# A change to a kernel

A Trainium2 kernel in raw Bass. Each change is traced through the code before it is run; then its result is given, and at the end why.

## The inputs

From the reference program:

~~~python
D_MODEL = 1024
BATCH = 1
SEQ = 512
DEPTH = 2
N_HEADS = 4
HEAD_DIM = D_MODEL // N_HEADS
BLOCK = 128
D_FF = 2816
N_EXPERTS = 8
TOP_K = 2
D_FF_EXPERT = D_FF // 4
PLE_DIM = 256
N_A = DEPTH // 2
N_B = DEPTH - N_A
N_DENSE = (DEPTH + 1) // 2
N_MOE = DEPTH // 2
DEEPNORM_ALPHA = (2.0 * DEPTH) ** 0.25
DEEPNORM_BETA = (8.0 * DEPTH) ** -0.25
FORGET_BIAS_INIT = 2.0
LN_EPS = 1e-5
kernel_name = "yoco_stickbreak_fox_moe_deepnorm"
_drawn_inputs = setup_inputs
def setup_inputs(seed: int = 0) -> dict:
    key = jax.random.key(seed)
    ks = jax.random.split(key, 20)
    d = D_MODEL
    f32 = jnp.float32
    sd = d ** -0.5
    beta = DEEPNORM_BETA
    nrm = lambda k, shape: jax.random.normal(k, shape, f32)
    x = nrm(ks[0], (BATCH, SEQ, d))
    p = nrm(ks[1], (DEPTH, BATCH, SEQ, PLE_DIM))
    qkv_col_scale = jnp.concatenate([jnp.ones((2 * d,), f32), jnp.full((d,), beta, f32)])
    a_w_qkv = nrm(ks[2], (N_A, d, 3 * d)) * sd * qkv_col_scale
    a_w_o = nrm(ks[3], (N_A, d, d)) * sd * beta
    kvf_col_scale = jnp.concatenate([jnp.ones((d,), f32), jnp.full((d,), beta, f32),
                                     jnp.ones((N_HEADS,), f32)])
    kvf_w = nrm(ks[4], (d, 2 * d + N_HEADS)) * sd * kvf_col_scale
    kvf_b_f = FORGET_BIAS_INIT + 0.1 * nrm(ks[5], (N_HEADS,))
    b_w_q = nrm(ks[6], (N_B, d, d)) * sd
    b_w_o = nrm(ks[7], (N_B, d, d)) * sd * beta
    ffn_w_gu = nrm(ks[8], (N_DENSE, d, 2 * D_FF)) * sd
    ffn_w_down = nrm(ks[9], (N_DENSE, D_FF, d)) * (D_FF ** -0.5) * beta
    moe_w_router = nrm(ks[10], (N_MOE, d, N_EXPERTS)) * sd
    moe_w_gu = nrm(ks[11], (N_MOE, N_EXPERTS, d, 2 * D_FF_EXPERT)) * sd
    moe_w_down = nrm(ks[12], (N_MOE, N_EXPERTS, D_FF_EXPERT, d)) * (D_FF_EXPERT ** -0.5) * beta
    ple_w_proj = nrm(ks[13], (DEPTH, PLE_DIM, d)) * (PLE_DIM ** -0.5) * beta
    ple_w_gate = nrm(ks[14], (DEPTH, d, d)) * sd
    ln_g = 1.0 + 0.02 * nrm(ks[15], (DEPTH, 2, d))
    ln_b = 0.02 * nrm(ks[16], (DEPTH, 2, d))
    return {"x": x, "p": p, "a_w_qkv": a_w_qkv, "a_w_o": a_w_o,
            "kvf_w": kvf_w, "kvf_b_f": kvf_b_f, "b_w_q": b_w_q, "b_w_o": b_w_o,
            "ffn_w_gu": ffn_w_gu, "ffn_w_down": ffn_w_down,
            "moe_w_router": moe_w_router, "moe_w_gu": moe_w_gu, "moe_w_down": moe_w_down,
            "ple_w_proj": ple_w_proj, "ple_w_gate": ple_w_gate,
            "ln_g": ln_g, "ln_b": ln_b}
def setup_inputs(seed=0):
    import zlib
    import numpy as np
    out = dict(_drawn_inputs(seed))
    spreads = {}
    factors = {'kvf_b_f': 64.0}
    for name, (base, spread) in spreads.items():
        noise = np.random.default_rng([zlib.crc32(name.encode()), seed]).standard_normal(out[name].shape)
        drawn = base * np.exp(spread * noise) if base else spread * noise
        out[name] = jnp.asarray(drawn.astype(out[name].dtype))
    for name, factor in factors.items():
        out[name] = (out[name] * factor).astype(out[name].dtype)
    return out
~~~

## The kernel

This version passes the check below. Parts that the changes do not touch are left out, as marked.

~~~python
from contextlib import ExitStack
import concourse.bass as bass
from concourse import mybir
F32 = mybir.dt.float32
R32 = mybir.dt.float32r
U32 = mybir.dt.uint32
I32 = mybir.dt.int32
ACT = mybir.ActivationFunctionType
ALU = mybir.AluOpType
AX = mybir.AxisListType
P = 128
SEQ = 512
D = 1024
KD = D // P
TT = SEQ // P
H = 4
DH = D // H
DT = DH // P
FF = 2816
# ... lines 20 to 26 stand in the diff
KP = PD // P
DEPTH = 2
ALPHA = (2.0 * DEPTH) ** 0.25
SCALE = 1.0 / float(DH) ** 0.5
EPS = 1e-5
NEG = -1e30
# ... lines 33 to 38 stand in the diff
TRI = sum(WID)
PHASES = [
# ... lines 41 to 47 stand in the diff
for _n, (_name, _count, _size) in enumerate(PHASES):
    BASE[_name], SIZE[_name], COUNT[_name] = _at, _size, _count
    NEXT_SIZE[_name] = PHASES[_n + 1][2] if _n + 1 < len(PHASES) else 0
    _at += _count
CHUNKS = _at
assert all(b % RAW == 0 for b in BASE.values())
SLOT_TILES = (NE + 1) * TT
# ... lines 55 to 65 left out
def share(t, n):
    return 1 if t < n - 1 else TT - n + 1
# ... lines 68 to 89 left out
def build(nc, x, p, a_w_qkv, a_w_o, kvf_w, kvf_b_f, b_w_q, b_w_o, ffn_w_gu, ffn_w_down,
          moe_w_router, moe_w_gu, moe_w_down, ple_w_proj, ple_w_gate, ln_g, ln_b, out):
    with ExitStack() as ctx:
        base = (nc.sbuf_base + 63) // 64 * 64
        place = [base]
        def at(name, shape, dt, offset):
            return nc.alloc_sbuf_tensor_at(name, shape, dt, offset=offset)
# ... lines 97 to 107 left out
        x_hi = sb("x_hi", [P, KD, SEQ], R32)
        x_lo = sb("x_lo", [P, KD, SEQ], R32)
        raw = [sb(f"raw{i}", [P, CH]) for i in range(RAW)]
        w_hi = [sb(f"w_hi{i}", [P, CH], R32) for i in range(SPLIT)]
        w_lo = [sb(f"w_lo{i}", [P, CH], R32) for i in range(SPLIT)]
        ident = sb("ident", [P, P])
# ... lines 114 to 154 left out
        store_i = sb("store_i", [P, TT], I32)
        place_i = sb("place_i", [P, SLOT_TILES], I32)
        token_i = sb("token_i", [P, SLOT_TILES], I32)
        G = (place[0] + 63) // 64 * 64
# ... lines 159 to 165 stand in the diff
        k_lo = at("k_lo", [P, KD, SEQ], R32, G + 48 * KB)
        v_hi = at("v_hi", [P, TT, D], R32, G + 64 * KB)
        v_lo = at("v_lo", [P, TT, D], R32, G + 80 * KB)
        h_hi = at("h_hi", [P, KF, SEQ], R32, G)
# ... lines 170 to 191 stand in the diff
        wk = lambda name, shape, dt, o: at(name, shape, dt, work0 + o)
        ln_a = wk("ln_a", [P, TRI], F32, 0)
        sp = wk("sp", [P, TRI], F32, 5 * KB)
        sp_hi = wk("sp_hi", [P, TRI], R32, 10 * KB)
        sp_lo = wk("sp_lo", [P, TRI], R32, 15 * KB)
# ... lines 197 to 204 left out
        WB = [(m + 1) * P for m in range(TT)]
        OB = [sum(WB[:m]) for m in range(TT)]
        bank = [ctx.enter_context(nc.psum_tensor(f"bank{i}", [P, 512], F32)) for i in range(8)]
# ... lines 208 to 210 left out
        raw_loaded = [sem(f"raw_loaded{i}") for i in range(RAW)]
        last_loaded = [sem(f"last_loaded{i}") for i in range(2)]
# ... lines 213 to 217 left out
        hi_ready = sem("hi_ready")
        lo_ready = sem("lo_ready")
        chunk_done = sem("chunk_done")
# ... lines 221 to 228 left out
        turned_hi = sem("turned_hi")
        turned_lo = sem("turned_lo")
# ... lines 231 to 296 left out
        silu_ready = sem("silu_ready")
        he_ready = sem("he_ready")
        he_turned = sem("he_turned")
        het_hi_ready = sem("het_hi_ready")
        het_ready = sem("het_ready")
        banks_out = sem("banks_out")
        y_stored = sem("y_stored")
# ... lines 304 to 314 left out
        def flat(slot, k, n):
            return raw[slot][:, 0:k * n].rearrange("p (k n) -> p k n", k=k)
# ... lines 317 to 320 left out
        def _(sp_eng):
# ... lines 322 to 334 left out
            def v_step(w, col0):
                wv = w.rearrange("(g k p) n -> g p k n", p=P, g=2)
                def step(q, i, j, last):
                    slot_free(q, j)
                    sp_eng.dma_start(flat(j, 4, 256), wv[j % 2][:, :, bass.ds(col0 + (2 * i + j // 2) * 256, 256)]
                                     ).then_inc(raw_loaded[j], 16)
                return step
            def gu_step(q, i, j, last):
                slot_free(q, j)
                sp_eng.dma_start(flat(j, KD, P), cols(ffn_w_gu[0], (2 * i + j // 2) * P + (j % 2) * FF)
                                 ).then_inc(raw_loaded[j], 16)
            def down_step(q, i, j, last):
                wd = ffn_w_down[0].rearrange("(g k p) n -> g p k n", p=P, g=2)
                slot_free(q, j)
                sp_eng.dma_start(flat(j, KF // 2, P), wd[j % 2][:, :, bass.ds((2 * i + j // 2) * P, P)]
                                 ).then_inc(raw_loaded[j], 16)
            def load_small():
                sp_eng.dma_start(w_f[:, :, :], cols(kvf_w, 2 * D, H)).then_inc(small_loaded, 16)
                sp_eng.dma_start(w_r[:, :, :], cols(moe_w_router[0], 0, NE)).then_inc(small_loaded, 16)
                sp_eng.dma_start(b_f[:, :], kvf_b_f.rearrange("(a h) -> a h", a=1).to_broadcast([P, H])).then_inc(small_loaded, 16)
            def load_p(layer):
                if layer:
                    sp_eng.wait_ge(turned, KD + KP + 1)
                sp_eng.dma_start(p_tok[:, :, :], p[layer].rearrange("b (t p) d -> (b p) t d", p=P)).then_inc(p_loaded, 16)
# ... lines 359 to 370 left out
            quads(sp_eng, "k1", from_cols(kvf_w, 0))
            quads(sp_eng, "v1", v_step(kvf_w, D))
            quads(sp_eng, "o1", from_cols(b_w_o[0], 0))
            quads(sp_eng, "proj1", from_cols(ple_w_proj[1], 0, KP, 256))
            q0 = BASE["moe"] // RAW
# ... lines 376 to 385 stand in the diff
                    slot_free(q0 + 3 * e + 2, c)
                    src = moe_w_down[0][bass.ds(e, 1), r0:r0 + full * P, col:col + 512]
                    sp_eng.dma_start(flat(c, 3, 512)[:, 0:full, :], src.rearrange("e (k p) n -> p (e k) n", p=P)
                                     ).then_inc(raw_loaded[c], 16)
                    if c % 2:
                        src = moe_w_down[0][bass.ds(e, 1), (KE - 1) * P:FE, col:col + 512]
                        sp_eng.dma_start(raw[c][0:FE_LAST, 1024:1536], src.rearrange("e p n -> (e p) n")
                                         ).then_inc(last_loaded[c // 2], 16)
            quads(sp_eng, "gate1", from_cols(ple_w_gate[1], 0))
            for t in range(TT):
                sp_eng.wait_ge(final_dve, t + 1)
                sp_eng.wait_ge(final_act, t + 1)
                sp_eng.dma_start(out.rearrange("b (t p) d -> (b p) t d", p=P)[:, t, :], o_tok[:, t, :]).then_inc(out_stored, 16)
            sp_eng.wait_ge(out_stored, 16 * TT)
        @block.gpsimd
        def _(pool):
            fills = [(ident, 0.0), (ones, 1.0), (mean_f, 1.0 / D), (neg_incl_f, -1.0), (cum, 1.0), (keep, 1.0),
                     (floor_a, 0.0), (clip_b, BIG)]
            for t, v in fills:
                last = pool.memset(t[:, :], v)
            last.then_inc(built, 1)
# ... lines 407 to 413 left out
            for t, op, fill, mult, step in cuts:
                pool.affine_select(out=t[:, :], in_=t[:, :], pattern=[[step, P]], compare_op=op, fill=fill,
                                   base=0, channel_multiplier=mult).then_inc(built, 1)
# ... lines 417 to 427 left out
            pool.dma_start(by_slot, list_rows[:, :]).then_inc(list_cleared, 16)
            pool.wait_ge(rows_copied, TT)
            pool.dma_start(x_dram.rearrange("(t p) d -> p t d", p=P), x_rows[:, :, :]).then_inc(y_stored, 16)
# ... lines 431 to 437 left out
            pool.dma_start(list_rows[:, :], by_slot).then_inc(list_loaded, 16)
            pool.wait_ge(list_ready, 1)
            pool.wait_ge(y_stored, 16)
            pool.wait_ge(tiles_ready, 1)
            def gather(e, indexed_to):
                pool.tensor_copy(gather_i[:, :], token_i[:, bass.ds(TT * e, TT)]).then_inc(indexed, 1)
                pool.wait_ge(indexed, indexed_to)
                def body(n):
                    for t in range(n):
                        pool.indirect_dma_start(
                            xg[:, t, :], None, x_dram,
                            bass.IndirectOffsetOnAxis(ap=gather_i[:, t:t + 1], axis=0)
                        ).then_inc(xg_loaded, 16 * share(t, n))
                by_tiles(pool, pool.value_load(tiles_i[0:1, bass.ds(e, 1)], min_val=1, max_val=TT), body)
# ... lines 452 to 463 stand in the diff
                by_tiles(pool, pool.value_load(tiles_i[0:1, bass.ds(e, 1)], min_val=1, max_val=TT), store)
            pool.wait_ge(y_stored, 16 * TT * NE + 16)
            for t in range(TT):
                for c, y in enumerate((y_one, y_two)):
                    r0 = c * SEQ + t * P
                    pool.dma_start(y[:, t, :], y_dram[r0:r0 + P, :]).then_inc(y_loaded[t], 16)
        @block.tensor
        def _(pe):
            def mm3(o, s_hi, s_lo, m_hi, m_lo, start, stop):
                pe.matmul(o, s_hi, m_hi, start=start, stop=False, skip_group_check=True)
                pe.matmul(o, s_hi, m_lo, start=False, stop=False, skip_group_check=True)
                return pe.matmul(o, s_lo, m_hi, start=False, stop=stop, skip_group_check=True)
            def weights(q, j):
                pe.wait_ge(lo_ready, 4 * q + j + 1)
# ... lines 478 to 484 stand in the diff
                        free_of(DRAINED[name] + 4 * i + j - 3)
                    elif j == 0:
# ... lines 487 to 493 stand in the diff
            def values(name):
                def step(q, i, j, last):
                    weights(q, j)
                    if j % 2 == 0:
                        free_of(DRAINED[name] + (0 if i == 0 and j == 0 else 4 * i + j - 2))
                    for t in range(TT):
                        for k in range(4):
                            w, kk = slice(k * 256, (k + 1) * 256), j % 2 * 4 + k
# ... lines 502 to 504 left out
                    mm.then_inc(chunk_done, 1)
                quads(pe, name, step)
            def norm(n):
                pe.wait_ge(drained, DRAINED[("gu", "proj0", "proj1", "gate1")[n]])
# ... lines 509 to 516 left out
            def embed(layer):
                pe.wait_ge(p_loaded, 16 * (layer + 1))
# ... lines 519 to 522 left out
                pe.wait_ge(turned_lo, KD + KP * (layer + 1))
                name = f"proj{layer}"
                def step(q, i, j, last):
                    weights(q, j)
                    free_of(DRAINED[name] + max(0, j - 1))
                    for s in range(2):
# ... lines 529 to 535 stand in the diff
            pe.wait_ge(x_loaded, 16 * TT)
            for k in range(KD):
                if k >= 4:
                    pe.wait_ge(turned_out, k - 3)
# ... lines 540 to 543 left out
            pe.transpose(bank[5][:, 0:64], ln_rows[:, :], ident[0:64, 0:64]).then_inc(turned, 1)
            pe.wait_ge(turned_lo, KD)
            pe.wait_ge(consts, CONSTS)
            pe.wait_ge(turned_out, KD)
            tiles("q0", x_hi, x_lo)
# ... lines 549 to 597 left out
            def down_step(q, i, j, last):
# ... lines 599 to 601 left out
                for k in range(KF // 2):
                    w, kk = slice(k * P, (k + 1) * P), j % 2 * (KF // 2) + k
# ... lines 604 to 707 left out
            def turn_x(e):
                def body(n):
                    pe.wait_ge(xg_loaded, 16 * TT * e + 16 * TT)
                    for t in range(n):
                        if t >= 2:
                            pe.wait_ge(xg_ready, TT * e + t - 1)
                        for k in range(KD):
                            mm = pe.transpose(bank[4 + t % 2 * 2 + k // 4][:, k % 4 * P:(k % 4 + 1) * P],
                                              xg[:, t, k * P:(k + 1) * P], ident[:, :])
# ... lines 717 to 726 stand in the diff
                            pe.wait_ge(banks_out, 8 * e + 4)
                        if c == 2:
                            pe.wait_ge(banks_out, 8 * e + 8)
# ... lines 730 to 773 stand in the diff
            pe.wait_ge(combined, TT)
            for k in range(KD):
                if k >= 4:
                    pe.wait_ge(drained, DRAINED["turn"] + k - 3)
                for t in range(TT):
                    mm = pe.transpose(bank[k % 4][:, t * P:(t + 1) * P], y_one[:, t, k * P:(k + 1) * P], ident[:, :])
# ... lines 780 to 786 stand in the diff
                for k in range(KD):
                    mm = pe.transpose(bank[2 * t + k // 4][:, k % 4 * P:(k % 4 + 1) * P], x_exact[:, k, t * P:(t + 1) * P],
                                      ident[:, :])
                mm.then_inc(final_turned, 1)
        @block.scalar
        def _(act):
            def split_hi(q, j, n, last64=None):
                act.wait_ge(raw_loaded[j], 16 * (q + 1))
                if not isinstance(q, int) or 4 * q + j >= SPLIT:
                    act.wait_ge(chunk_done, 4 * q + j - 1)
                if last64 is None:
                    act.copy(w_hi[j % 2][:, 0:n], raw[j][:, 0:n]).then_inc(hi_ready, 1)
                else:
                    act.wait_ge(last_loaded[j // 2], last64)
                    act.copy(w_hi[j % 2][:, 0:1024], raw[j][:, 0:1024])
                    act.copy(w_hi[j % 2][0:FE_LAST, 1024:1536], raw[j][0:FE_LAST, 1024:1536]).then_inc(hi_ready, 1)
            def ahead(name, q, j, last):
# ... lines 804 to 809 stand in the diff
                    act.wait_ge(chunk_done, 4 * q + j + 1)
                    act.activation(dst[:, 4 * i + j, :], bank[j][:, :], ACT.Copy, scale=scale).then_inc(out_hi, 1)
                quads(act, name, step, peel=True)
            def values_hi(name):
                def step(q, i, j, last):
# ... lines 815 to 817 left out
                    act.wait_ge(chunk_done, 4 * q + j + 1)
# ... lines 819 to 823 left out
            def sum_hi(n, k):
                act.wait_ge(summed, KD * n + k + 1)
                act.copy(x_hi[:, k, :], x_exact[:, k, :]).then_inc(y_hi_ready, 1)
# ... lines 827 to 834 left out
            def norm(n):
                for k in range(KD):
# ... lines 837 to 839 left out
                    act.activation(sq[k % 2][:, :], x_exact[:, k, :], ACT.Square).then_inc(squared, 1)
                act.wait_ge(var_done, KD * (n + 1))
                act.wait_ge(consts, CONSTS)
                act.activation(rstd[:, :], bank[5][:, :], ACT.Sqrt, bias=eps[:, 0:1]).then_inc(std_ready, 1)
                for k in range(KD):
                    g, b = ln_cols[:, n * KD + k:n * KD + k + 1], ln_cols[:, 32 + n * KD + k:33 + n * KD + k]
                    act.wait_ge(normed, KD * n + k + 1)
                    act.activation(x_hi[:, k, :], x_exact[:, k, :], ACT.Identity, bias=b, scale=g)
                    act.activation(x_exact[:, k, :], x_exact[:, k, :], ACT.Identity, bias=b, scale=g).then_inc(affine, 1)
            def embed(layer):
# ... lines 850 to 861 stand in the diff
                if layer == 0:
                    for k in range(KD):
                        act.wait_ge(embedded, k + 1)
                        act.copy(x_hi[:, k, :], x_exact[:, k, :]).then_inc(affine, 1)
            split_hi(0, 0, SIZE["q0"])
            for k in range(KD):
                act.wait_ge(turned_out, k + 1)
                act.copy(x_hi[:, k, :], x_exact[:, k, :]).then_inc(turned_hi, 1)
            tiles_hi("q0", q_hi, SCALE)
# ... lines 871 to 874 left out
            for h in range(H):
# ... lines 876 to 887 left out
                for g, (lo, hi) in enumerate(((OFF[1], TRI), (0, OFF[1]))):
                    act.wait_ge(sp_ready, 2 * h + g + 1)
                    act.copy(sp_hi[:, lo:hi], sp[:, lo:hi]).then_inc(sp_hi_ready, 1)
# ... lines 891 to 936 left out
            def turned_b(h):
                for m in range(TT):
# ... lines 939 to 942 left out
                    src = bank[4 + m % 2][:, 0:WB[m]].rearrange("p (n t) -> p n t", t=P)
                    act.copy(wt_hi[:, 0:m + 1, m * P:(m + 1) * P], src).then_inc(wt_hi_ready, 1)
            for h in range(H):
                exps_b(h)
                turned_b(h)
                for d in range(DT):
                    act.wait_ge(mixed, KD + DT * h + d + 1)
                    act.copy(q_hi[:, DT * h + d, :], bank[6 + d][:, :]).then_inc(mix_hi, 1)
            residual_hi("o1", 2)
            norm(2)
            for t in range(TT):
                act.wait_ge(rows_turned, t + 1)
                act.copy(x_rows[:, t, 0:512], bank[t % 2 * 2][:, :])
                act.copy(x_rows[:, t, 512:1024], bank[t % 2 * 2 + 1][:, :]).then_inc(rows_copied, 1)
# ... lines 957 to 959 left out
            q0 = BASE["moe"] // RAW
# ... lines 961 to 963 left out
            def x_high(e):
                def body(n):
                    for t in range(n):
                        act.wait_ge(xg_turned, TT * e + t + 1)
                        for b in range(2):
                            op = act.copy(x_hi[:, 4 * b:4 * b + 4, t * P:(t + 1) * P],
# ... lines 970 to 1011 stand in the diff
                sum_hi(3, k)
            norm(3)
            gate(1, 3)
            for t in range(TT):
                act.wait_ge(final_turned, t + 1)
                act.copy(o_tok[:, t, 0:512], bank[2 * t][:, :]).then_inc(final_act, 1)
        @block.vector
        def _(dve):
            def minus(dst, a, b):
                return dve.tensor_tensor(dst, a, b, ALU.subtract)
            def split_lo(q, j, n, last64=False):
                dve.wait_ge(hi_ready, 4 * q + j + 1)
                if last64:
                    minus(w_lo[j % 2][:, 0:1024], raw[j][:, 0:1024], w_hi[j % 2][:, 0:1024].bitcast(F32))
                    minus(w_lo[j % 2][0:FE_LAST, 1024:1536], raw[j][0:FE_LAST, 1024:1536],
                          w_hi[j % 2][0:FE_LAST, 1024:1536].bitcast(F32)).then_inc(lo_ready, 1)
                else:
                    minus(w_lo[j % 2][:, 0:n], raw[j][:, 0:n], w_hi[j % 2][:, 0:n].bitcast(F32)).then_inc(lo_ready, 1)
            def ahead(name, q, j, last):
# ... lines 1031 to 1036 stand in the diff
            def tiles_lo(name, hi, lo, scale=1.0):
                def step(q, i, j, last):
                    ahead(name, q, j, last)
                    dve.wait_ge(out_hi, OUT_HI[name] + 4 * i + j + 1)
                    low(lo[:, 4 * i + j, :], bank[j][:, :], hi[:, 4 * i + j, :], scale).then_inc(drained, 1)
# ... lines 1042 to 1054 left out
            def add_residual(n, k, psum):
                dve.scalar_tensor_tensor(out=x_exact[:, k, :], in0=x_exact[:, k, :], scalar=ALPHA, in1=psum,
                                         op0=ALU.mult, op1=ALU.add).then_inc(summed, 1)
                dve.wait_ge(y_hi_ready, KD * n + k + 1)
                return minus(x_lo[:, k, :], x_exact[:, k, :], x_hi[:, k, :].bitcast(F32))
            def residual(name, n):
                def step(q, i, j, last):
                    ahead(name, q, j, last)
                    if name != "down":
                        dve.wait_ge(chunk_done, 4 * q + j + 1)
                        add_residual(n, 4 * i + j, bank[j][:, :]).then_inc(drained, 1)
                    elif j % 2:
                        dve.wait_ge(chunk_done, 4 * q + j + 1)
                        add_residual(n, 2 * i + j // 2, bank[j // 2][:, :]).then_inc(drained, 2)
                quads(dve, name, step, peel=True)
            def norm(n):
                dve.wait_ge(mean_done, n + 1)
                for k in range(KD):
                    minus(x_exact[:, k, :], x_exact[:, k, :], bank[4][:, :]).then_inc(centred, 1)
                dve.wait_ge(std_ready, n + 1)
                dve.reciprocal(rstd[:, :], rstd[:, :]).then_inc(rstd_ready, 1)
                dve.wait_ge(rstd_ready, n + 1)
                dve.wait_ge(squared, KD * (n + 1))
                for k in range(KD):
                    dve.tensor_tensor(x_exact[:, k, :], x_exact[:, k, :], rstd[:, :], ALU.mult).then_inc(normed, 1)
                done = [0, KD, 3 * KD, 4 * KD][n]
                for k in range(KD):
                    dve.wait_ge(affine, done + k + 1)
                    minus(x_lo[:, k, :], x_exact[:, k, :], x_hi[:, k, :].bitcast(F32)).then_inc(x_ready, 1)
            def embed(layer):
# ... lines 1085 to 1091 stand in the diff
                    for s in range(2):
                        op = dve.tensor_copy(proj[:, 2 * j + s, :], bank[j % 2 * 2 + s][:, :])
                    op.then_inc(drained, 1)
                quads(dve, name, step)
# ... lines 1096 to 1102 stand in the diff
                    dve.wait_ge(drained, DRAINED[name] + k + 1)
                    dve.tensor_tensor(x_exact[:, k, :], x_exact[:, k, :], proj[:, k, :], ALU.add).then_inc(embedded, 1)
                quads(dve, name, step)
                if layer == 0:
                    for k in range(KD):
                        dve.wait_ge(affine, 2 * KD + k + 1)
                        minus(x_lo[:, k, :], x_exact[:, k, :], x_hi[:, k, :].bitcast(F32)).then_inc(x_ready, 1)
# ... lines 1110 to 1113 left out
            dve.tensor_copy(neg_incl[:, :], neg_incl_f[:, :]).then_inc(consts, 1)
# ... lines 1115 to 1118 left out
            for k in range(KD):
                dve.wait_ge(turned_hi, k + 1)
                minus(x_lo[:, k, :], x_exact[:, k, :], x_hi[:, k, :].bitcast(F32)).then_inc(turned_lo, 1)
            dve.wait_ge(turned, KD + 1)
            dve.tensor_copy(ln_cols[:, :], bank[5][:, 0:64]).then_inc(consts, 1)
            tiles_lo("q0", q_hi, q_lo, SCALE)
# ... lines 1125 to 1216 left out
            for h in range(H):
                scores_b(h)
                weights_b(h)
                for m in range(TT):
                    s = TT * h + m
                    dve.wait_ge(wt_hi_ready, s + 1)
                    src = bank[4 + m % 2][:, 0:WB[m]].rearrange("p (n t) -> p n t", t=P)
# ... lines 1224 to 1278 left out
            dve.tensor_copy(place_c[:, :], bank[6][:, 0:SLOT_TILES]).then_inc(list_step, 1)
# ... lines 1280 to 1285 left out
            dve.tensor_tensor(past[0][:, :], past[0][:, :], past[1][:, :], ALU.add).then_inc(list_step, 1)
            dve.wait_ge(list_step, 3)
            dve.tensor_tensor(token_i[:, :], past[0][:, :], place_c[:, :], ALU.add).then_inc(list_ready, 1)
            q0 = BASE["moe"] // RAW
# ... lines 1290 to 1293 left out
            def x_low(e):
                def body(n):
                    for t in range(n):
                        dve.wait_ge(xg_hi_ready, TT * e + t + 1)
                        for b in range(2):
                            k, s = slice(4 * b, 4 * b + 4), slice(t * P, (t + 1) * P)
                            op = low(x_lo[:, k, s], bank[4 + t % 2 * 2 + b][:, :].rearrange("p (k t) -> p k t", t=P),
# ... lines 1301 to 1335 stand in the diff
                dve.wait_ge(y_step, t + 1)
                dve.scalar_tensor_tensor(out=y_one[:, t, :], in0=y_two[:, t, :], scalar=g_two[:, t:t + 1],
                                         in1=y_one[:, t, :], op0=ALU.mult, op1=ALU.add).then_inc(combined, 1)
            for k in range(KD):
# ... lines 1340 to 1361 left out
~~~

## The check

Each version is built for the chip and then run in the instruction-level simulator with its race detector on. The run must end, and the outputs must be finite and agree with the reference within bounds. A version can fail by a data race, a semaphore race, a deadlock, NaN or inf, wrong values, a read of memory that it has not written, or a refusal by the build. The simulator fills memory that was never written with NaN and refuses most reads of bytes that still belong to an earlier tile.

## Change 1, to the kernel above

~~~diff
--- before.py
+++ after.py
@@ -20,7 +20,7 @@
 KF = FF // P
 NE = 8
 FE = 704
-FC = FE // 2
+FC = (3 * P, FE - 3 * P)
 KE = -(-FE // P)
 FE_LAST = FE - (KE - 1) * P
 PD = 256
@@ -33,6 +33,7 @@
 BIG = 3e38
 RAW = 4
 SPLIT = 2
+DEEP = 4
 CH = 1536
 WID = [SEQ - n * P for n in range(TT)]
 OFF = [sum(WID[:n]) for n in range(TT)]
@@ -41,7 +42,7 @@
     ("q0", 8, KD * P), ("k0", 8, KD * P), ("v0", 8, 4 * 256), ("o0", 8, KD * P),
     ("gu", 2 * KF, KD * P), ("down", 16, KF // 2 * P), ("proj0", 4, KP * 256), ("gate0", 8, KD * P),
     ("q1", 8, KD * P), ("k1", 8, KD * P), ("v1", 8, 4 * 256), ("o1", 8, KD * P),
-    ("proj1", 4, KP * 256), ("moe", NE * 12, 4 * FC), ("gate1", 8, KD * P),
+    ("proj1", 4, KP * 256), ("moe", NE * 12, 4 * FC[0]), ("gate1", 8, KD * P),
 ]
 BASE, SIZE, COUNT, NEXT_SIZE = {}, {}, {}, {}
 _at = 0
@@ -159,7 +160,7 @@
         KB = 1024
         assert G + 96 * KB <= nc.sbuf_usable_end, (G, nc.sbuf_usable_end)
         x_tok = at("x_tok", [P, TT, D], F32, G)
-        neg_incl_f = at("neg_incl_f", [P, P], F32, G + 92 * KB)
+        neg_incl_f = at("neg_incl_f", [P, P], F32, G + 90 * KB)
         q_hi = at("q_hi", [P, KD, SEQ], R32, G)
         q_lo = at("q_lo", [P, KD, SEQ], R32, G + 16 * KB)
         k_hi = at("k_hi", [P, KD, SEQ], R32, G + 32 * KB)
@@ -170,22 +171,24 @@
         h_lo = at("h_lo", [P, KF, SEQ], R32, G + 44 * KB)
         proj = at("proj", [P, KD, SEQ], F32, G)
         sig = at("sig", [P, KD, SEQ], F32, G + 16 * KB)
-        pt_hi = at("pt_hi", [P, KP, SEQ], R32, G + 88 * KB)
-        pt_lo = at("pt_lo", [P, KP, SEQ], R32, G + 92 * KB)
-        sq = [at(f"sq{i}", [P, SEQ], F32, G + (64 + 2 * i) * KB) for i in range(2)]
-        rstd = at("rstd", [P, SEQ], F32, G + 68 * KB)
+        pt_hi = [at(f"pt_hi{l}", [P, KP, SEQ], R32, G + (88, 28)[l] * KB) for l in range(2)]
+        pt_lo = [at(f"pt_lo{l}", [P, KP, SEQ], R32, G + (92, 32)[l] * KB) for l in range(2)]
+        sq = [at(f"sq{i}", [P, SEQ], F32, G + (58 + 2 * i) * KB) for i in range(2)]
+        rstd = at("rstd", [P, SEQ], F32, G + 62 * KB)
         he = at("he", [P, TT, KE * P], F32, G + 16 * KB)
         het_hi = at("het_hi", [P, KE, SEQ], R32, G + 28 * KB)
         het_lo = at("het_lo", [P, KE, SEQ], R32, G + 40 * KB)
         xg = at("xg", [P, TT, D], F32, G + 52 * KB)
         x_rows = at("x_rows", [P, TT, D], F32, G + 68 * KB)
-        y_tok = at("y_tok", [P, TT, D], F32, G + 68 * KB)
-        sel = at("sel", [P, 2, TT, NE], F32, G + 84 * KB)
-        sel_any = at("sel_any", [P, TT, NE], F32, G + 84 * KB + 256)
-        slot_all = at("slot_all", [P, TT, NE], F32, G + 84 * KB + 384)
-        list_rows = at("list_rows", [SLOT_TILES, P], F32, G + 84 * KB + 512)
-        place_c = at("place_c", [P, SLOT_TILES], F32, G + 85 * KB + 256)
-        past = [at(f"past{i}", [P, SLOT_TILES], F32, G + 85 * KB + 512 + 256 * i) for i in range(2)]
+        y_tok = at("y_tok", [P, TT, D], F32, G + 52 * KB)
+        sel = at("sel", [P, 2, TT, NE], F32, G + 92 * KB)
+        sel_any = at("sel_any", [P, TT, NE], F32, G + 92 * KB + 256)
+        slot_all = at("slot_all", [P, TT, NE], F32, G + 92 * KB + 384)
+        list_rows = at("list_rows", [SLOT_TILES, P], F32, G + 92 * KB + 512)
+        place_c = at("place_c", [P, SLOT_TILES], F32, G + 93 * KB + 256)
+        past = [at(f"past{i}", [P, SLOT_TILES], F32, G + 93 * KB + 512 + 256 * i) for i in range(2)]
+        w_hi += [at(f"w_hi{i}", [P, CH], R32, G + (68 + 12 * (i - SPLIT)) * KB) for i in range(SPLIT, DEEP)]
+        w_lo += [at(f"w_lo{i}", [P, CH], R32, G + (74 + 12 * (i - SPLIT)) * KB) for i in range(SPLIT, DEEP)]
         y_one = at("y_one", [P, TT, D], F32, G + 16 * KB)
         y_two = at("y_two", [P, TT, D], F32, G + 32 * KB)
         o_tok = at("o_tok", [P, TT, D], F32, G)
@@ -376,10 +379,10 @@
             with sp_eng.Fori(0, NE) as e:
                 for c in range(8):
                     half, up, kh = c // 4, c // 2 % 2, c % 2
-                    col = up * FE + half * FC
-                    src = moe_w_gu[0][bass.ds(e, 1), kh * 4 * P:(kh + 1) * 4 * P, col:col + FC]
+                    col = up * FE + half * FC[0]
+                    src = moe_w_gu[0][bass.ds(e, 1), kh * 4 * P:(kh + 1) * 4 * P, col:col + FC[half]]
                     slot_free(q0 + 3 * e + c // RAW, c % RAW)
-                    sp_eng.dma_start(flat(c % RAW, 4, FC), src.rearrange("e (k p) n -> p (e k) n", p=P)
+                    sp_eng.dma_start(flat(c % RAW, 4, FC[half]), src.rearrange("e (k p) n -> p (e k) n", p=P)
                                      ).then_inc(raw_loaded[c % RAW], 16)
                 for c in range(4):
                     full, r0, col = (3, 2)[c % 2], c % 2 * 3 * P, c // 2 * 512
@@ -452,12 +455,12 @@
             gather(0, 1)
             with pool.Fori(0, NE) as e:
                 pool.wait_ge(xg_turned, TT * e + TT)
+                pool.wait_ge(y_stored, 16 * TT * e + 16)
                 gather(e + 1, 2 * e + 2)
                 def store(n):
                     for t in range(n):
                         pool.indirect_dma_start(y_dram, bass.IndirectOffsetOnAxis(ap=store_i[:, t:t + 1], axis=0),
                                                 y_tok[:, t, :], None).then_inc(y_stored, 16 * share(t, n))
-                pool.wait_ge(y_stored, 16 * TT * e + 16)
                 pool.tensor_copy(store_i[:, :], place_i[:, bass.ds(TT * e, TT)]).then_inc(indexed, 1)
                 pool.wait_ge(indexed, 2 * e + 3)
                 pool.wait_ge(banks_out, 8 * e + 16)
@@ -478,7 +481,7 @@
             def free_of(value):
                 if not isinstance(value, int) or value > 0:
                     pe.wait_ge(drained, value)
-            def tiles(name, m_hi, m_lo, ahead=0):
+            def tiles(name, m_hi, m_lo, ahead=0, slots=SPLIT):
                 def step(q, i, j, last):
                     weights(q, j)
                     if not isinstance(i, int) or i or ahead:
@@ -487,7 +490,7 @@
                         free_of(DRAINED[name])
                     for k in range(KD):
                         w = slice(k * P, (k + 1) * P)
-                        mm = mm3(bank[j][:, :], w_hi[j % 2][:, w], w_lo[j % 2][:, w], m_hi[:, k, :], m_lo[:, k, :],
+                        mm = mm3(bank[j][:, :], w_hi[j % slots][:, w], w_lo[j % slots][:, w], m_hi[:, k, :], m_lo[:, k, :],
                                  k == 0, k == KD - 1)
                     mm.then_inc(chunk_done, 1)
                 quads(pe, name, step)
@@ -529,7 +532,7 @@
                         for k in range(KP):
                             w = slice(k * 256 + s * P, k * 256 + (s + 1) * P)
                             mm = mm3(bank[j % 2 * 2 + s][:, :], w_hi[j % 2][:, w], w_lo[j % 2][:, w],
-                                     pt_hi[:, k, :], pt_lo[:, k, :], k == 0, k == KP - 1)
+                                     pt_hi[layer][:, k, :], pt_lo[layer][:, k, :], k == 0, k == KP - 1)
                     mm.then_inc(chunk_done, 1)
                 quads(pe, name, step)
             pe.wait_ge(built, BUILT)
@@ -717,10 +720,32 @@
                         mm.then_inc(xg_turned, share(t, n))
                 by_tiles(pe, count(e), body)
             q0 = BASE["moe"] // RAW
-            def first_product(e):
+            def first_half(t, c, e):
+                half, up, kh = c // 4, c // 2 % 2, c % 2
+                for k in range(4):
+                    w, kk = slice(k * FC[half], (k + 1) * FC[half]), kh * 4 + k
+                    mm = mm3(bank[4 * up + t][:, 0:FC[half]], x_hi[:, kk, t * P:(t + 1) * P],
+                             x_lo[:, kk, t * P:(t + 1) * P], w_hi[c % DEEP][:, w], w_lo[c % DEEP][:, w],
+                             kk == 0, kk == KD - 1)
+                return mm
+            def second_half(t, c):
+                for k in range(3):
+                    kk = c % 2 * 3 + k
+                    r, w = (FE_LAST if kk == KE - 1 else P), slice(k * 512, (k + 1) * 512)
+                    mm = mm3(bank[4 * (c // 2) + t][:, :], het_hi[0:r, kk, t * P:(t + 1) * P],
+                             het_lo[0:r, kk, t * P:(t + 1) * P], w_hi[c][0:r, w], w_lo[c][0:r, w],
+                             kk == 0, kk == KE - 1)
+                return mm
+            def turn_hidden(e, half, n):
+                for t in range(n):
+                    pe.wait_ge(he_ready, 8 * e + half * TT + t + 1)
+                    for k in range(3):
+                        mm = pe.transpose(bank[4 + t][:, k * P:(k + 1) * P],
+                                          he[:, t, (3 * half + k) * P:(3 * half + k + 1) * P], ident[:, :])
+                    mm.then_inc(he_turned, share(t, n))
+            def until_turned(e):
                 def body(n):
                     for c in range(8):
-                        half, up, kh = c // 4, c // 2 % 2, c % 2
                         weights(q0 + 3 * e + c // RAW, c % RAW)
                         if c == 0:
                             pe.wait_ge(xg_ready, TT * e + TT)
@@ -730,44 +755,34 @@
                         if c == 4:
                             pe.wait_ge(silu_ready, 8 * e + TT)
                         if c == 6:
-                            pe.wait_ge(he_ready, 8 * e + TT)
+                            pe.wait_ge(het_ready, 8 * e + TT)
                         for t in range(n):
-                            for k in range(4):
-                                w, kk = slice(k * FC, (k + 1) * FC), kh * 4 + k
-                                mm = mm3(bank[4 * up + t][:, 0:FC], x_hi[:, kk, t * P:(t + 1) * P],
-                                         x_lo[:, kk, t * P:(t + 1) * P], w_hi[c % 2][:, w], w_lo[c % 2][:, w],
-                                         kk == 0, kk == KD - 1)
+                            mm = first_half(t, c, e)
                         mm.then_inc(chunk_done, 1)
+                        if c == 4:
+                            turn_hidden(e, 0, n)
+                    weights(q0 + 3 * e + 2, 0)
+                    pe.wait_ge(silu_ready, 8 * e + 2 * TT)
                     for t in range(n):
-                        pe.wait_ge(he_ready, 8 * e + TT + t + 1)
-                        if t >= 2:
-                            pe.wait_ge(het_ready, TT * e + t - 1)
-                        for k in range(KE):
-                            mm = pe.transpose(bank[t % 2 * 2 + k // 4][:, k % 4 * P:(k % 4 + 1) * P],
-                                              he[:, t, k * P:(k + 1) * P], ident[:, :])
-                        mm.then_inc(he_turned, share(t, n))
-                    pe.wait_ge(he_ready, 8 * e + 2 * TT)
+                        mm = second_half(t, 0)
+                    mm.then_inc(chunk_done, 1)
+                    turn_hidden(e, 1, n)
                 by_tiles(pe, count(e), body)
             def second_product(e):
                 def body(n):
-                    pe.wait_ge(het_ready, TT * e + TT)
-                    for c in range(4):
+                    for c in range(1, 4):
                         weights(q0 + 3 * e + 2, c)
                         if c == 2:
                             pe.wait_ge(xg_ready, TT * e + 2 * TT)
                         for t in range(n):
-                            for k in range(3):
-                                kk = c % 2 * 3 + k
-                                r, w = (FE_LAST if kk == KE - 1 else P), slice(k * 512, (k + 1) * 512)
-                                mm = mm3(bank[4 * (c // 2) + t][:, :], het_hi[0:r, kk, t * P:(t + 1) * P],
-                                         het_lo[0:r, kk, t * P:(t + 1) * P], w_hi[c % 2][0:r, w], w_lo[c % 2][0:r, w],
-                                         kk == 0, kk == KE - 1)
+                            mm = second_half(t, c)
                         mm.then_inc(chunk_done, 1)
                 by_tiles(pe, count(e), body)
             pe.wait_ge(list_ready, 1)
             turn_x(0)
             with pe.Fori(0, NE) as e:
-                first_product(e)
+                until_turned(e)
+                pe.wait_ge(het_ready, 8 * e + 2 * TT)
                 turn_x(e + 1)
                 second_product(e)
             pe.wait_ge(banks_out, 8 + 8 * NE)
@@ -780,7 +795,7 @@
                 mm.then_inc(acc_turned, 1)
             norm(3)
             pe.wait_ge(x_ready, 5 * KD)
-            tiles("gate1", x_hi, x_lo)
+            tiles("gate1", x_hi, x_lo, slots=DEEP)
             pe.wait_ge(drained, DRAINED["gate1"] + KD)
             pe.wait_ge(embedded, 2 * KD)
             for t in range(TT):
@@ -804,6 +819,12 @@
                 n = NEXT_SIZE[name] if last else SIZE[name]
                 if n:
                     split_hi(q + (j + 1) // RAW, (j + 1) % RAW, n)
+            def deep_ahead(q, i, j):
+                if 4 * i + j + DEEP - 1 < COUNT["gate1"]:
+                    c = 4 * q + j + DEEP - 1
+                    act.wait_ge(raw_loaded[c % RAW], 16 * (c // RAW + 1))
+                    act.wait_ge(chunk_done, c + 1 - DEEP)
+                    act.copy(w_hi[c % DEEP][:, 0:SIZE["gate1"]], raw[c % RAW][:, 0:SIZE["gate1"]]).then_inc(hi_ready, 1)
             def tiles_hi(name, dst, scale=1.0):
                 def step(q, i, j, last):
                     ahead(name, q, j, last)
@@ -850,12 +871,15 @@
                 name = f"proj{layer}"
                 for k in range(KP):
                     act.wait_ge(turned, KD + 1 + KP * layer + k + 1)
-                    act.copy(pt_hi[:, k, :], bank[6 + k][:, :]).then_inc(turned_hi, 1)
+                    act.copy(pt_hi[layer][:, k, :], bank[6 + k][:, :]).then_inc(turned_hi, 1)
                 quads(act, name, lambda q, i, j, last: ahead(name, q, j, last))
             def gate(layer, n):
                 name = f"gate{layer}"
                 def step(q, i, j, last):
-                    ahead(name, q, j, last)
+                    if layer:
+                        deep_ahead(q, i, j)
+                    else:
+                        ahead(name, q, j, last)
                     act.wait_ge(chunk_done, 4 * q + j + 1)
                     act.activation(sig[:, 4 * i + j, :], bank[j][:, :], ACT.Sigmoid).then_inc(gated, 1)
                 quads(act, name, step, peel=True)
@@ -970,42 +994,54 @@
                                                 bank[4 + t % 2 * 2 + b][:, :].rearrange("p (k t) -> p k t", t=P))
                         op.then_inc(xg_hi_ready, share(t, n))
                 by_tiles(act, count(e), body)
-            def first_product(e):
+            def deep_hi(e, c):
+                e, c = (e, c) if c < 12 else (e + 1, c - 12)
+                q, j = q0 + 3 * e + c // RAW, c % RAW
+                act.wait_ge(raw_loaded[j], 16 * (q + 1))
+                act.wait_ge(chunk_done, 4 * q + j + 1 - DEEP)
+                n = 4 * FC[c // 4] if c < 8 else (1536, 1024)[c % 2]
+                op = act.copy(w_hi[j][:, 0:n], raw[j][:, 0:n])
+                if c in (9, 11):
+                    act.wait_ge(last_loaded[c // 2 % 2], 16 * e + 16)
+                    op = act.copy(w_hi[j][0:FE_LAST, 1024:1536], raw[j][0:FE_LAST, 1024:1536])
+                op.then_inc(hi_ready, 1)
+            def hidden_hi(e, half, n):
+                for t in range(n):
+                    act.wait_ge(he_turned, 8 * e + half * TT + t + 1)
+                    act.copy(het_hi[:, 3 * half:3 * half + 3, t * P:(t + 1) * P],
+                             bank[4 + t][:, 0:3 * P].rearrange("p (k t) -> p k t", t=P)
+                             ).then_inc(het_hi_ready, share(t, n))
+            def until_turned(e):
                 def body(n):
-                    for c in range(8):
-                        half, up, kh = c // 4, c // 2 % 2, c % 2
-                        split_hi(q0 + 3 * e + (c + 1) // RAW, (c + 1) % RAW, 4 * FC if c < 7 else 1536)
-                        if up == 0 and kh == 1:
+                    act.preload_act_table_set("silu_and_others")
+                    for c in range(9):
+                        deep_hi(e, c + DEEP - 1)
+                        if c in (1, 5):
+                            half = c // 4
                             act.wait_ge(chunk_done, 4 * q0 + 12 * e + c + 1)
                             for t in range(n):
-                                act.activation(he[:, t, half * FC:(half + 1) * FC], bank[t][:, 0:FC], ACT.Silu
-                                               ).then_inc(silu_ready, share(t, n))
-                    for t in range(n):
-                        act.wait_ge(he_turned, TT * e + t + 1)
-                        act.copy(het_hi[:, 0:4, t * P:(t + 1) * P],
-                                       bank[t % 2 * 2][:, :].rearrange("p (k t) -> p k t", t=P))
-                        act.copy(het_hi[:, 4:KE, t * P:(t + 1) * P],
-                                       bank[t % 2 * 2 + 1][:, 0:2 * P].rearrange("p (k t) -> p k t", t=P)).then_inc(het_hi_ready, share(t, n))
+                                act.activation(he[:, t, half * FC[0]:half * FC[0] + FC[half]],
+                                               bank[t][:, 0:FC[half]], ACT.Silu).then_inc(silu_ready, share(t, n))
+                        if c in (4, 8):
+                            hidden_hi(e, c // 8, n)
                 by_tiles(act, count(e), body)
             def second_product(e):
                 def body(n):
-                    for c in range(4):
-                        if c < 3:
-                            split_hi(q0 + 3 * e + 2, c + 1, 1536, 16 * e + 16 if c % 2 == 0 else None)
-                        else:
-                            split_hi(q0 + 3 * e + 3, 0, 4 * FC)
+                    for c in range(1, 4):
+                        deep_hi(e, 8 + c + DEEP - 1)
                         if c % 2:
                             act.wait_ge(chunk_done, 4 * q0 + 12 * e + 8 + c + 1)
-                            if c == 1:
-                                act.wait_ge(y_stored, 16 * TT * e + 16)
                             for t in range(n):
                                 act.copy(y_tok[:, t, c // 2 * 512:(c // 2 + 1) * 512],
-                                               bank[4 * (c // 2) + t][:, :]).then_inc(banks_out, share(t, n))
+                                         bank[4 * (c // 2) + t][:, :]).then_inc(banks_out, share(t, n))
                 by_tiles(act, count(e), body)
+            act.wait_ge(y_stored, 16)
+            for c in range(1, DEEP - 1):
+                deep_hi(0, c)
             x_high(0)
             act.nop().then_inc(banks_out, 8)
             with act.Fori(0, NE) as e:
-                first_product(e)
+                until_turned(e)
                 x_high(e + 1)
                 second_product(e)
             for k in range(KD):
@@ -1031,6 +1067,12 @@
                 n = NEXT_SIZE[name] if last else SIZE[name]
                 if n:
                     split_lo(q + (j + 1) // RAW, (j + 1) % RAW, n)
+            def deep_ahead(q, i, j):
+                if 4 * i + j + DEEP - 1 < COUNT["gate1"]:
+                    c, n = 4 * q + j + DEEP - 1, SIZE["gate1"]
+                    dve.wait_ge(hi_ready, c + 1)
+                    minus(w_lo[c % DEEP][:, 0:n], raw[c % RAW][:, 0:n], w_hi[c % DEEP][:, 0:n].bitcast(F32)
+                          ).then_inc(lo_ready, 1)
             def low(dst, psum, hi, scale=1.0):
                 return dve.scalar_tensor_tensor(out=dst, in0=psum, scalar=scale, in1=hi.bitcast(F32),
                                                 op0=ALU.mult, op1=ALU.subtract)
@@ -1085,7 +1127,7 @@
                 name = f"proj{layer}"
                 for k in range(KP):
                     dve.wait_ge(turned_hi, KD + KP * layer + k + 1)
-                    low(pt_lo[:, k, :], bank[6 + k][:, :], pt_hi[:, k, :]).then_inc(turned_lo, 1)
+                    low(pt_lo[layer][:, k, :], bank[6 + k][:, :], pt_hi[layer][:, k, :]).then_inc(turned_lo, 1)
                 def step(q, i, j, last):
                     ahead(name, q, j, last)
                     dve.wait_ge(chunk_done, 4 * q + j + 1)
@@ -1096,7 +1138,10 @@
             def gate(layer):
                 name = f"gate{layer}"
                 def step(q, i, j, last):
-                    ahead(name, q, j, last)
+                    if layer:
+                        deep_ahead(q, i, j)
+                    else:
+                        ahead(name, q, j, last)
                     k = 4 * i + j
                     dve.wait_ge(gated, GATED[name] + k + 1)
                     dve.tensor_tensor(proj[:, k, :], proj[:, k, :], sig[:, k, :], ALU.mult).then_inc(drained, 1)
@@ -1301,35 +1346,44 @@
                                      x_hi[:, k, s])
                         op.then_inc(xg_ready, share(t, n))
                 by_tiles(dve, count(e), body)
-            def first_product(e):
+            def deep_lo(e, c):
+                e, c = (e, c) if c < 12 else (e + 1, c - 12)
+                q, j = q0 + 3 * e + c // RAW, c % RAW
+                dve.wait_ge(hi_ready, 4 * q + j + 1)
+                n = 4 * FC[c // 4] if c < 8 else (1536, 1024)[c % 2]
+                op = minus(w_lo[j][:, 0:n], raw[j][:, 0:n], w_hi[j][:, 0:n].bitcast(F32))
+                if c in (9, 11):
+                    op = minus(w_lo[j][0:FE_LAST, 1024:1536], raw[j][0:FE_LAST, 1024:1536],
+                               w_hi[j][0:FE_LAST, 1024:1536].bitcast(F32))
+                op.then_inc(lo_ready, 1)
+            def turned_lo_parts(e, half, n):
+                for t in range(n):
+                    k, s = slice(3 * half, 3 * half + 3), slice(t * P, (t + 1) * P)
+                    dve.wait_ge(het_hi_ready, 8 * e + half * TT + t + 1)
+                    low(het_lo[:, k, s], bank[4 + t][:, 0:3 * P].rearrange("p (k t) -> p k t", t=P), het_hi[:, k, s]
+                        ).then_inc(het_ready, share(t, n))
+            def until_turned(e):
                 def body(n):
-                    for c in range(8):
-                        half, up, kh = c // 4, c // 2 % 2, c % 2
-                        split_lo(q0 + 3 * e + (c + 1) // RAW, (c + 1) % RAW, 4 * FC if c < 7 else 1536)
-                        if up == 1 and kh == 1:
+                    for c in range(9):
+                        deep_lo(e, c + DEEP - 1)
+                        if c in (3, 7):
+                            half = c // 4
                             dve.wait_ge(chunk_done, 4 * q0 + 12 * e + c + 1)
                             for t in range(n):
-                                o = he[:, t, half * FC:(half + 1) * FC]
+                                o = he[:, t, half * FC[0]:half * FC[0] + FC[half]]
                                 dve.wait_ge(silu_ready, 8 * e + half * TT + t + 1)
-                                dve.tensor_tensor(o, o, bank[4 + t][:, 0:FC], ALU.mult).then_inc(he_ready, share(t, n))
-                    for t in range(n):
-                        dve.wait_ge(het_hi_ready, TT * e + t + 1)
-                        s = slice(t * P, (t + 1) * P)
-                        low(het_lo[:, 0:4, s], bank[t % 2 * 2][:, :].rearrange("p (k t) -> p k t", t=P), het_hi[:, 0:4, s])
-                        low(het_lo[:, 4:KE, s], bank[t % 2 * 2 + 1][:, 0:2 * P].rearrange("p (k t) -> p k t", t=P),
-                            het_hi[:, 4:KE, s]).then_inc(het_ready, share(t, n))
+                                dve.tensor_tensor(o, o, bank[4 + t][:, 0:FC[half]], ALU.mult).then_inc(he_ready, share(t, n))
+                        if c in (4, 8):
+                            turned_lo_parts(e, c // 8, n)
                 by_tiles(dve, count(e), body)
-            def second_product(e):
-                for c in range(4):
-                    if c < 3:
-                        split_lo(q0 + 3 * e + 2, c + 1, 1536, c % 2 == 0)
-                    else:
-                        split_lo(q0 + 3 * e + 3, 0, 4 * FC)
+            for c in range(1, DEEP - 1):
+                deep_lo(0, c)
             x_low(0)
             with dve.Fori(0, NE) as e:
-                first_product(e)
+                until_turned(e)
                 x_low(e + 1)
-                second_product(e)
+                for c in range(1, 4):
+                    deep_lo(e, 8 + c + DEEP - 1)
             for t in range(TT):
                 dve.wait_ge(y_loaded[t], 32)
                 dve.tensor_scalar(y_one[:, t, :], y_one[:, t, :], g_one[:, t:t + 1], None, ALU.mult).then_inc(y_step, 1)
~~~

### Trace

1. The hunks, in order.
- `FC` becomes (384, 320), and a gate/up chunk is at most 1536 columns.
- `DEEP = 4`; the moe size becomes 1536.
- Addresses move (KB past `G`): `neg_incl_f` 90; layer 1 `pt_hi`/`pt_lo` 28/32; `sq` 58 to 62; `rstd` 62; `y_tok` 52, on top of `xg`; `sel` to `past` 92 to 94; new `w_hi`/`w_lo` slots 2 and 3 at 68, 74, 80, 86.
- SP: columns follow `FC[half]`.
- Pool: the `y_stored` wait moves before `gather(e + 1)`.
- PE: hidden transposes are split in halves through banks 4 to 7, and second-product chunk 0 moves earlier. `gate1` uses four slots.
- ACT and DVE: splits run three chunks ahead; `he_turned`, `het_hi_ready` and `het_ready` count 8 per expert; gate1 uses `deep_ahead`.

2. Space. Each weight slot is 1536*4 = 6144 bytes: 68-74, 74-80, 80-86, 86-92. `sel` starts at 92 and `past` ends at 94, inside the asserted 96. No growth.

3. Chunk shapes. For c = 4, col is 384 and the width 320, so n = 4*320 = 1280, and PE slices k*320. Last column with up = 1: 704+384+320 = 1408 = 2*704. Chunks 8 and 10 give n = 1536. Chunks 9 and 11 give 1024 plus 64 partitions of 1024:1536. `last_loaded[c // 2 % 2]` is 0 for c = 9 and 1 for c = 11, which is SP's `last_loaded[c // 2]` for local 1 and 3. Value 16e+16 matches one load per expert.

4. Does `y_tok` on `xg` lose data? In trip e Pool waits `y_stored` 16*TT*e+16, so the stores of expert e-1 have finished reading; only then does it gather e+1. PE waits the full `xg_loaded`, transposes, and only afterwards runs second-product chunks 1 to 3. ACT writes `y_tok` after `chunk_done` 4q0+12e+10, and the Trainium skill's tensor engine page says matmuls complete in program order, so every transpose has read `xg`. The next gather waits for the stores of e: for e = 0 it needs 16 before and 80 in trip 1. Ordered on all sides, and the removed ACT wait is implied by this chain.

5. Banks in the expert loop. Chunk 4 overwrites banks 0-3 after `silu_ready` 8e+4. The first turns write bank 4+t after `he_ready` 8e+t+1, the DVE's read of that bank. Chunk 6 reuses banks 4-7 after `het_ready` 8e+4; that read follows ACT's through `het_hi_ready`. Chunk 8 writes banks 0-3 after `silu_ready` 8e+8. The second turns wait `he_ready` 8e+5+t. `turn_x(e + 1)` writes banks 4-7 after `pe.wait_ge(het_ready, 8 * e + 2 * TT)`. Second-product c = 2 waits `xg_ready` for those readers. `banks_out` starts at 8, so waits of 8e+4 and 8e+8 fit.

6. Contents of `het`. Chunk 8 reads blocks 0-2, ready since chunk 6. Chunk 9 reads 3-5 after the 8e+8 wait. With n = 1, `share` gives 4 per half; with n = 4 it gives 1+1+1+1. Totals are 8 per expert at e = 0 and e = 7. Transposed columns 704:768 of `he` include padding, but the last block is read only on 64 rows.

7. Deadlock? ACT c = 0 splits chunk 3 and needs `chunk_done` through chunk -1. At c = 4 it splits 7, then waits `he_turned`; PE turns after chunk 4, needing DVE's c = 3 multiply, which needs hi of chunk 6, chunk 3 done and ACT's Silu from its c = 1 step. At c = 8 it splits 11 (chunk 7 done), then waits turns after chunk 8, whose low half DVE made at c = 5. The tail splits 12, 13, 14 need chunks 8, 9, 10. All waits are met by earlier work. PE's `turn_x(e + 1)` needs the gather, which now also waits the stores of e-1; Pool issued those one trip earlier. No cycle.

8. The seam into the four slots. Chunk 4q0+0 was split by proj1's last `ahead` into slot 0. Then `deep_hi(0, 1)` writes `w_hi[1]` after `chunk_done` 4q0+1+1-4 = 4q0-2. But proj1's chunk 4q0-1 has j = 3 and reads `w_hi[j % 2]` = `w_hi[1]`; that needs 4q0. The old `split_hi` waited 4q0. Is the gap closed elsewhere? `y_stored` 16 covers only the x rows. ACT's embedding steps wait no such count either.

9. Continuing the seam. `x_high(0)` loads `tiles_i` through `count(0)`, and no wait stands between the definitions and that call except `y_stored` and those inside `deep_hi`, so, unless these order the load too, the wait for the tile counts must be among the omitted lines, ahead of the deep splits. `tiles_i` belongs to the routing computation. DVE's `embed` waits `chunk_done` 4q+j+1, i.e. 4q0 at its last step. If that runs before the routing signal which ACT awaits, ACT is ordered after chunk 4q0-1. The placement of `embed(1)` is left out, so the race is possible but not shown. For slot 2 there is no earlier proj1 user; chunk 3 waits 4q0 itself.

10. `x_rows` at 68-84 against slots 2 and 3. `act.wait_ge(y_stored, 16)` precedes `deep_hi(0, 2)`, and DVE follows through `hi_ready`. That closes the copy's read.

11. Layer 1 `pt` at 28-36 covers the old `q_lo` and `k_hi`; ACT writes after PE's turns, later than o1 on PE. `sig` and `het_hi` overwrite it only after later PE work. `sq` and `rstd` at 58-64 lie in `k_lo`, `h_lo` or `xg`, each finished: norm(3) follows `combined`, hence the stores.

12. Gate1. Trip e = 7 splits chunks 0-2 at 1536 columns, while 1024 are loaded; the rest of each raw slot holds older written values and PE never reads it. `deep_ahead` supplies local 3 to 7, waiting c-3. PE uses j%4. The comparison on `i` needs Python integers; `quads` is omitted. `preload_act_table_set` on ACT is likewise a builder call whose rules are unseen.

13. Weighing. The loop's counts, banks and aliases close. The riskiest access is `deep_hi(0, 1)` into `w_hi[1]`: its own wait is two short, and only the omitted routing wait can close it; such a wait likely exists before `count(0)`. The forecast leans to a pass, with a data race on `w_hi[1]` as the main alternative.

Verdict before the run: it passes the check (chance of passing: 63 in 100).

### Result

The version failed with a data race.

~~~text
RaceCondition: Single-core race (core 0)
WRITE(w_hi1_57) without proper synchronization with prior op READ(w_hi1_57) which is PE instruction #4543, but this WRITE is only synchronized with PE instructions through #4541.
Prior Instruction I-4380 :  PE Matmult out=[dt.float32@bank2_set:[[512, 128], [1, 512]]] in=[dt.float32r@pt_lo1_122_set:[[1024, 128], [1, 512]], dt.float32r@w_hi1_57_set:[[1536, 128], [1, 128]]] start_tensor_calc=False stop_tensor_calc=False tile_size=(128, 128) tile_position=(0, 0) 
Current Instruction I-7751 : ACT TensorCopy wait:S[chunk_done]>=138 out=[dt.float32r@w_hi1_57_set:[[1536, 128], [1, 1536]]] in=[dt.float32@raw1_53_set:[[1536, 128], [1, 1536]]]  update:S[hi_ready]++1
~~~

## Trying a fix

Step 8 found this fault. The ACT copy I-7751 is `deep_hi(0, 1)`, whose wait of 138 is 4*35-2; I-4380 is a `proj1` matmul reading `w_hi[1]`. A repair must supply `chunk_done` 140, 4*q0, once, where two slots become four.

~~~diff
--- before.py
+++ after.py
@@ -1037,4 +1037,5 @@
                 by_tiles(act, count(e), body)
             act.wait_ge(y_stored, 16)
+            act.wait_ge(chunk_done, 4 * q0)
             for c in range(1, DEEP - 1):
                 deep_hi(0, c)
~~~

At count 140 every `proj1` matmul is complete, so ACT may write `w_hi[1]`; DVE's write of `w_lo[1]` follows through `hi_ready`. Inside the loop and at `gate1` the lag of four matches four slots. Deadlock is unlikely: chunk 140 is split by the last `ahead` of `proj1`, so ACT has already supplied all splits that PE needs to reach 140. A second fault around the moved addresses or in omitted lines remains the main risk. Chance of passing: 82 in 100.

The patched version passed the check.

The pass confirms that waiting for count 140 before the early splits closes the race with no deadlock in the simulator; the patched version was not run on a chip. The patch cures the fault and gives up only the unsafe early start of `deep_hi(0, 1)`; the following slot-2 split waits behind it on ACT anyway. The forecast's argument against deadlock rests on left-out lines, since ACT's `embed(1)` call is not printed. Its "must supply `chunk_done` 140" is too strict: any order that puts the copy after the matmuls of chunk 139 would also do.

## Why change 1 failed

A slot's next writer must be ordered after its last reader, here by its own wait or an earlier one, whichever modulus that reader used. `split_hi` gave this in the passing kernel: its `4 * q + j - 1` is 140 for the same chunk. The Trainium skill's architecture overview calls unsynchronised access to the same memory by two engines a real hazard, so a chip could multiply with the wrong weights; not run.

The trace in hindsight. Step 8 found the fault, and its "that needs 4q0" was evidence enough that the change had dropped two counts. Step 9 then softened it with "the wait for the tile counts must be among the omitted lines, ahead of the deep splits". That does not close the gap: such a wait orders ACT after chunk 4q0-1 only if the signal it awaits follows that chunk, which the print does not show. The report shows that no left-out line ordered ACT after that `proj1` read.

Step 9 itself left open whether such a wait would follow proj1's last chunk. Step 13, which named this access the riskiest, should have forecast the race and not a pass. Step 9's figure for chunk 3, and its statement that slot 2 has no proj1 reader, are right.

To carry over. When a ring's slot count changes between phases, recompute the first reuse of each old slot against the phase before, which still indexes it by the old modulus. A wait formula built on the new depth can fall short there.
